# A change to a kernel

A Trainium2 kernel in Tile for eight cores. Each change is traced through the code before it is run; then its result is given, and at the end why.

## The inputs

From the reference program:

~~~python
D_MODEL = 1024
BATCH = 1
SEQ = 512
DEPTH = 1
D_SC = 512
SC_KERNEL = 3
D_POOL = 512
POOL_WINDOWS = (2, 4, 8, 16)
N_POOL_GROUPS = 4
POOL_GROUP = D_POOL // N_POOL_GROUPS
POOL_OUT_GROUP = D_MODEL // N_POOL_GROUPS
D_CONF = 512
CONF_KERNEL = 31
N_DIFF_HEADS = 4
DIFF_HEAD_DIM = 64
D_DIFF_QK = N_DIFF_HEADS * 2 * DIFF_HEAD_DIM
D_DIFF_V = N_DIFF_HEADS * 2 * DIFF_HEAD_DIM
Q_BLOCK = 128
N_BRANCHES = 4
N_IN = 3 * D_SC + D_POOL + 2 * D_CONF + 2 * D_DIFF_QK + D_DIFF_V + N_BRANCHES * D_MODEL
D_FF = 2816
FFN_KERNEL = 3
EPS = 1e-6
kernel_name = "hybrid_parallel_gated_mixers"
_first_inputs = setup_float32
_narrow_inputs = setup_float32
~~~

The reference program's inputs, by name, type and shape, before any split over the cores:

~~~text
x: bfloat16 [1, 512, 1024]
mix_norm: bfloat16 [1, 1024]
w_in: bfloat16 [1, 1024, 8704]
sc_conv: bfloat16 [1, 3, 512]
sc_out: bfloat16 [1, 512, 1024]
pool_w: bfloat16 [1, 4, 128, 256]
pool_scale: bfloat16 [1, 1024]
conf_conv: bfloat16 [1, 31, 512]
conf_conv_b: bfloat16 [1, 512]
conf_ln_g: bfloat16 [1, 512]
conf_ln_b: bfloat16 [1, 512]
conf_out: bfloat16 [1, 512, 1024]
q_norm: bfloat16 [1, 64]
k_norm: bfloat16 [1, 64]
lambda_q1: bfloat16 [1, 64]
lambda_k1: bfloat16 [1, 64]
lambda_q2: bfloat16 [1, 64]
lambda_k2: bfloat16 [1, 64]
diff_subln: bfloat16 [1, 128]
diff_out: bfloat16 [1, 512, 1024]
w_o: bfloat16 [1, 1024, 1024]
ffn_norm: bfloat16 [1, 1024]
ffn_up: bfloat16 [1, 1024, 5632]
ffn_conv: bfloat16 [1, 3, 5632]
ffn_down: bfloat16 [1, 2816, 1024]
~~~

## The kernel

This version passes the check below.

~~~python
import numpy as np
from concourse import bass, mybir
from concourse.libnrt import ArmIdentity
from concourse.kernels.custom_comms.operand import get_peer_info
BF = mybir.dt.bfloat16
FP16 = mybir.dt.float16
F32 = mybir.dt.float32
ALL = ("core_a", "core_b", "hbm")
Q4 = ("core_a", "core_b")
GROUP = [list(range(8))]
ACT = mybir.ActivationFunctionType
OP = mybir.AluOpType
EPS = 1e-6
NEG = -1e30
HALO = 32
OWN = 256
LOC = HALO + OWN
S = 512
def input_shard_spec():
    return {
        "sc_conv": (None, None, Q4),
        "sc_out": (None, None, Q4),
        "pool_w": (None, Q4, None, None),
        "pool_scale": (None, Q4),
        "conf_conv": (None, None, Q4),
        "conf_conv_b": (None, Q4),
        "conf_ln_g": (None, Q4),
        "conf_ln_b": (None, Q4),
        "conf_out": (None, None, Q4),
        "diff_out": (None, None, Q4),
        "ffn_down": (None, ALL, None),
    }
def _cores():
    return {a.logical: a.pa for a in (ArmIdentity(k, n=128) for k in range(128))}
def _bf16(a):
    import ml_dtypes
    return np.ascontiguousarray(a.astype(ml_dtypes.bfloat16))
def _masks():
    out = np.zeros((2, 128, 896), np.float32)
    row = np.arange(128)[:, None]
    for h in range(2):
        for c0, n, r0 in ((0, 384, 0), (384, 512, 128)):
            out[h, :, c0:c0 + 256] = 0.0 if h else -NEG
            out[h, :, c0 + 256:c0 + n] = np.where(np.arange(n - 256)[None] <= row + r0, 0.0, -NEG)
    return out
def _halo():
    out = np.ones((2, 96, 1), np.float32)
    out[0, 0:HALO] = 0.0
    return out
def _bands():
    out = np.zeros((8, 128, 512), np.float32)
    s = np.arange(128)[:, None]
    t = np.arange(128)[None, :]
    for g, w in enumerate((2, 4, 8, 16)):
        inside = (s <= t) & (s > t - w)
        edge = inside / np.minimum(t + 1, w) - (s == t)
        inner = inside / w - (s == t)
        before = (s - 128 > t - w) / w
        for h in range(2):
            o = out[2 * g + h]
            o[:, 0:128] = inner if h else edge
            o[:, 128:256] = inner
            o[:, 256:384] = before
            if h:
                o[0:HALO, 384:512] = before[128 - HALO:]
    return out
def kernel(tc, ins, outs):
    nc = tc.nc
    pid = nc.partition_id()
    q4 = nc.snap(pid // 2)
    half = nc.snap(pid % 2)
    E = mybir.EngineType
    with tc.sbuf_pool(name="sb", bufs=1) as pool, tc.psum_pool(name="ps", bufs=7) as psum:
        with tc.manual_schedule(engines={E.PE, E.DVE, E.Activation, E.Pool, E.SP}):
            _body(tc, nc, pool, psum, ins, outs, pid, q4, half)
def _body(tc, nc, pool, psum, ins, outs, pid, q4, half):
    def sb(shape, name, dt=BF, tag=None):
        return pool.tile(shape, dt, name=name, tag=tag or name)
    def ps():
        return psum.tile([128, 512], F32, name="ps", tag="ps")
    def psb(dt=BF):
        return psum.tile([128, 1024], dt, name="psb", tag="ps")
    mm, tr = nc.tensor.matmul, nc.tensor.transpose
    V, A, P = nc.vector, nc.scalar, nc.gpsimd
    AX = mybir.AxisListType.X
    I32 = mybir.dt.int32
    ident_d = nc.inline_tensor(_bf16(np.eye(128)), name="ident_c")
    masks_d = nc.inline_tensor(_bf16(_masks()), name="masks_c")
    bands_d = nc.inline_tensor(_bf16(_bands()), name="bands_c")
    halo_d = nc.inline_tensor(_halo(), name="halo_c")
    xw = sb([96, 3, 1024], "xw")
    ident = sb([128, 128], "ident")
    hm = sb([96, 1], "hm", F32)
    ones_bf = sb([128, 512], "ones_bf")
    V.memset(ones_bf[:, 0:128], 1.0)
    V.memset(ones_bf[:, 128:], 1.0)
    junk = sb([128, 1024], "junk")
    xin = ins["x"][0]
    nc.sync.dma_start(out=xw[:, 1, :], in_=xin[bass.ds(half * 256 + 64, 96), :])
    nc.gpsimd.dma_start(out=ident[:], in_=ident_d[:, :])
    nc.scalar.dma_start(out=xw[HALO:96, 0, :], in_=xin[bass.ds(half * 256, 64), :])
    A.activation(junk[:, 0:1], ones_bf[:, 0:1], ACT.Sqrt)
    nc.sync.dma_start(out=xw[0:HALO, 0, :], in_=xin[bass.ds(half * 224, HALO), :])
    nc.scalar.dma_start(out=xw[:, 2, :], in_=xin[bass.ds(half * 256 + 160, 96), :])
    nc.scalar.dma_start(out=hm[:], in_=halo_d[bass.ds(half, 1), :, :].rearrange("o p n -> (o p) n"))
    parB = sb([32, 128], "parB")
    V.memset(parB[:], 0.0)
    eps = sb([128, 1], "eps", F32)
    V.memset(eps[:], EPS)
    nhalf = sb([128, 2], "nhalf", F32)
    V.memset(nhalf[:], -0.5)
    qTz = sb([128, 2, 256], "qTz", FP16)
    V.memset(qTz[:], 0.0)
    parA = sb([8, 128], "parA")
    parC = sb([31, 128], "parC")
    parD = sb([10, 128], "parD")
    parK = sb([2, 128], "parK")
    fcv = sb([6, 352], "fcv")
    nc.gpsimd.dma_start(out=parC[:, :], in_=ins["conf_conv"][0])
    nc.gpsimd.dma_start(out=parA[:, :], in_=ins["mix_norm"][0].rearrange("(k p) -> k p", p=128))
    R = {n: i for i, n in enumerate(("conf_conv_b", "conf_ln_g", "conf_ln_b", "diff_subln",
                                     "lambda_q1", "lambda_k1", "lambda_q2", "lambda_k2", "sc_conv"))}
    def prow(eng, n, cols=128, c0=0, rows=1):
        src = ins[n][0] if rows > 1 else ins[n][:, :]
        return eng.dma_start(out=parB[R[n]:R[n] + rows, c0:c0 + cols], in_=src)
    for n in ("conf_conv_b", "lambda_q1", "lambda_k1", "lambda_q2", "lambda_k2"):
        prow(nc.gpsimd, n, 64 if n[0] == "l" else 128)
    chain = []
    def load(out, in_, depth=3):
        d = nc.sync.dma_start(out=out, in_=in_)
        if len(chain) >= depth:
            tc.add_manual_dep(d.ins, chain[-depth].ins.name, mybir.DependencyInfo(mybir.DependencyClass.Sync, mybir.DependencyReason.DATA), reason="pace")
        chain.append(d)
    wz_src = ins["w_in"][0][:, 0:4608].rearrange("(k p) (i q n) -> p k i q n", p=128, i=9, q=4)
    wz = sb([128, 8, 9, 128], "wz")
    slot = {"q": 0, "k": 1, "a": 2, "g": 3, "v": 4, "pool": 5, "b": 6, "c": 7, "x": 8}
    col = {"b": 0, "c": 1, "x": 2, "pool": 3, "a": 4, "g": 5, "q": 6, "k": 7, "v": 8}
    def load_z(n):
        load(out=wz[:, :, slot[n], :], in_=wz_src[:, :, col[n], bass.ds(q4, 1), :], depth=2 if n in "cxb" else 4)
    def wzt(n, k):
        return wz[:, k, slot[n], :]
    masks = sb([128, 896], "masks")
    bands = sb([128, 512], "bands")
    for n in ("q", "k", "g"):
        load_z(n)
    for d in range(2):
        nc.sync.dma_start(out=parK[0:1, 64 * d:64 * d + 64], in_=ins["q_norm"][:, :])
        nc.sync.dma_start(out=parK[1:2, 64 * d:64 * d + 64], in_=ins["k_norm"][:, :])
    for n in ("a", "v", "pool", "c"):
        load_z(n)
    nc.sync.dma_start(out=masks[:], in_=masks_d[bass.ds(half, 1), :, :].rearrange("o p n -> (o p) n"))
    load_z("x")
    load_z("b")
    wg = sb([128, 8, 4, 256], "wg")
    wg_src = ins["w_in"][0][:, 4608:8704].rearrange("(k p) (b q n) -> p k b q n", p=128, b=4, q=4)
    def load_g(b):
        for k in (0, 4):
            load(out=wg[:, k:k + 4, b, :], in_=wg_src[:, k:k + 4, b, bass.ds(q4, 1), :])
    load_g(1)
    nc.sync.dma_start(out=bands[:], in_=bands_d[bass.ds(pid, 1), :, :].rearrange("o p n -> (o p) n"))
    pw = sb([128, 256], "pw")
    nc.sync.dma_start(out=pw[:], in_=ins["pool_w"][0, 0])
    nc.sync.dma_start(out=parD[0:2, :], in_=ins["pool_scale"][0].rearrange("(a p) -> a p", p=128))
    nc.sync.dma_start(out=parD[2:10, :], in_=ins["ffn_norm"][0].rearrange("(k p) -> k p", p=128))
    fc_src = ins["ffn_conv"][0].rearrange("t (g n) -> t g n", g=2)
    wout = {}
    xo = sb([64, 1024], "xo")
    for t, (n, b) in enumerate((("sc_out", 0), ("conf_out", 2), ("diff_out", 3))):
        load_g(b)
        wout[n] = sb([128, 4, 256], n)
        load(out=wout[n][:], in_=ins[n][0].rearrange("(q p) n -> p q n", p=128))
        nc.sync.dma_start(out=fcv[2 * t:2 * t + 2, :], in_=fc_src[t, :, bass.ds(pid * 352, 352)])
    for h in range(2):
        nc.sync.dma_start(out=xo[h * 32:(h + 1) * 32, :], in_=ins["x"][0, bass.ds(pid * 32 + h * 256, 32), :])
    wo = sb([128, 8, 1024], "wo")
    wo_src = ins["w_o"][0].rearrange("(k p) n -> p k n", p=128)
    for n in range(0, 1024, 256):
        for k in (0, 4):
            load(out=wo[:, k:k + 4, n:n + 256], in_=wo_src[:, k:k + 4, n:n + 256], depth=3)
    wup = sb([128, 8, 2, 352], "wup")
    wup_src = ins["ffn_up"][0].rearrange("(k p) (g n) -> p k g n", p=128, g=2)
    FT = [(0, 128), (128, 128), (256, 96)]
    wdn = sb([128, 3, 1024], "wdn")
    def held(d, after):
        tc.add_manual_dep(d.ins, after.ins.name, mybir.DependencyInfo(mybir.DependencyClass.Sync, mybir.DependencyReason.DATA), reason="late")
    def load_wup(parts, after):
        for j, (g, k) in enumerate(parts):
            load(out=wup[:, k:k + 4, g, :], in_=wup_src[:, k:k + 4, g, bass.ds(pid * 352, 352)])
            if j == 0:
                held(chain[-1], after)
    def load_wdn(after):
        for i, (o, n) in enumerate(FT):
            load(out=wdn[0:n, i, :], in_=ins["ffn_down"][0, o:o + n, :])
            if i == 0:
                held(chain[-1], after)
    stall = sb([128, 8, 4], "stall", F32)
    gat = sb([128, 8, OWN], "gat")
    gsc = sb([128, 8, OWN], "gsc")
    gcf = sb([128, 8, OWN], "gcf")
    mrow = [sb([128, 8, 32], f"mrow{a}") for a in range(2)]
    kT = sb([128, 512], "kT", FP16)
    vpeer = sb([128, 2, 128], "vpeer")
    import contextlib
    es = contextlib.ExitStack()
    cc = es.enter_context(tc.collective(replica_groups=GROUP, shared_outs=[t[:] for t in (stall, gsc, gat, gcf, *mrow, kT, vpeer)], sems=8))
    cores = _cores()
    def to_peer(out, in_, sem):
        for arm in tc.SwitchCoreId([mybir.EngineType.Pool], n=128):
            to = get_peer_info(arm.pa, cores[arm.logical ^ 1])
            cc.remote_dma(out, in_, remote_sem=sem, pid=to.peer_pid, routing_id=to.peer_routing_id, dma_engine_mask=to.peer_dma_mask)
    REP = "R p f -> S p R f"
    def rsqrt_pool(out, ssum, mul, n):
        V.tensor_scalar(out, ssum, mul, EPS, OP.mult, OP.add)
        P.tensor_tensor(out, out, nhalf[0:out.shape[0], 0:n], OP.pow)
    warm = psum.tile([128, 512], F32, name="warm", tag="warm", bufs=1)
    def warm_up(n):
        for _ in range(n):
            mm(warm[:], ones_bf[:, 0:128], ones_bf[:], start=True, stop=True)
    warm_up(3)
    ident16 = sb([128, 128], "ident16", FP16)
    V.tensor_copy(ident16[:], ident[:])
    ppA = sb([128, 8], "ppA", F32)
    wcol = sb([128, 31], "wcol")
    parps = psb()
    tr(parps[:, 0:31], parC[:, :], ident[0:31, 0:31])
    warm_up(1)
    tr(parps[:, 32:40], parA[:, :], ident[0:8, 0:8])
    warm_up(2)
    dconv = sb([128, 31, 128], "dconv")
    def diag_pool(j0, n):
        P.affine_select(dconv[:, j0:j0 + n, :], wcol[:, j0:j0 + n].unsqueeze(2).broadcast_to([128, n, 128]),
                        pattern=[[0, n], [1, 128]], compare_op=OP.is_equal, fill=0.0, base=0, channel_multiplier=-1)
    ssum = sb([128, 6], "ssum", F32)
    rstd = sb([128, 3], "rstd", F32)
    junk2 = sb([128, 512], "junk2")
    diag = sb([96, 3, 96], "diag", FP16)
    hL = sb([128, 8, LOC], "hL", FP16)
    hps = [ps() for _ in range(7)] + [warm]
    def squares(t):
        A.activation(junk[0:96, 0:512], xw[:, t, 0:512], ACT.Square, scale=1.0 / 32, accum_out=ssum[0:96, t:t + 1])
        V.tensor_tensor_reduce(junk2[0:96, :], xw[:, t, 512:], xw[:, t, 512:], 1.0 / 1024, EPS, OP.mult, OP.add, ssum[0:96, 3 + t:4 + t])
    def root(t):
        A.activation(rstd[0:96, t:t + 1], ssum[0:96, t:t + 1], ACT.Sqrt, bias=ssum[0:96, 3 + t:4 + t])
    def scaled_identity(t):
        V.reciprocal(rstd[0:96, t:t + 1], rstd[0:96, t:t + 1])
        if t == 0:
            V.tensor_scalar(diag[:, t, :], ident[0:96, 0:96], rstd[0:96, t:t + 1], hm[:, 0:1], OP.mult, OP.mult)
        else:
            V.tensor_scalar(diag[:, t, :], ident[0:96, 0:96], rstd[0:96, t:t + 1], None, OP.mult)
    def transpose_own(t):
        for k in range(8):
            mm(hps[k][:, t * 96:(t + 1) * 96], xw[:, t, k * 128:(k + 1) * 128], diag[:, t, :], start=True, stop=True)
    squares(1)
    root(1)
    squares(0)
    V.tensor_copy(wcol[:], parps[:, 0:31])
    V.tensor_copy(ppA[:], parps[:, 32:40])
    scaled_identity(1)
    root(0)
    squares(2)
    scaled_identity(0)
    root(2)
    scaled_identity(2)
    for t in (1, 0, 2):
        transpose_own(t)
        if t == 1:
            for k in range(2):
                mm(hps[k][:, LOC:512], ones_bf[:, 0:128], ones_bf[:, 0:512 - LOC], start=True, stop=True)
    diag_pool(0, 16)
    diag_pool(16, 15)
    prow(nc.gpsimd, "sc_conv", rows=3)
    for n in ("diff_subln", "conf_ln_g", "conf_ln_b"):
        prow(nc.gpsimd, n)
    for k in range(8):
        if k % 2 == 0:
            V.tensor_scalar(hL[:, k, :], hps[k][:, 0:LOC], ppA[:, k:k + 1], None, OP.mult)
        else:
            A.activation(hL[:, k, :], hps[k][:, 0:LOC], ACT.Copy, scale=ppA[:, k:k + 1])
    kq = ps()
    for t in range(2):
        for k in range(8):
            mm(kq[:, t * 256:(t + 1) * 256], hL[:, k, HALO + t * 128:HALO + (t + 1) * 128],
               wz[:, k, 0:2, :].rearrange("p a b -> p (a b)"), start=k == 0, stop=k == 7)
    ksq = sb([128, 512], "ksq")
    kss = sb([128, 8], "kss", F32)
    krs = sb([128, 8], "krs", F32)
    A.activation(junk[:, 0:1], ones_bf[:, 0:1], ACT.Tanh)
    A.activation(ksq[:], kq[:], ACT.Square)
    V.tensor_reduce(kss[:], ksq[:].rearrange("p (t d) -> p t d", d=64), AX, OP.add)
    aps, gps = ps(), ps()
    NC_ = OWN + 30
    for k in range(8):
        mm(gps[:, 0:NC_], wzt("g", k), hL[:, k, 2:LOC], start=k == 0, stop=k == 7)
    kgps = psb()
    tr(kgps[:, 0:2], parK[:], ident[0:2, 0:2])
    for k in range(8):
        mm(aps[:, 0:NC_], wzt("a", k), hL[:, k, 2:LOC], start=k == 0, stop=k == 7)
    th = sb([128, NC_], "th")
    A.activation(th[:], gps[:, 0:NC_], ACT.Tanh, scale=0.5)
    xv = sb([128, 8], "nx", F32)
    y = sb([128, 8], "ny", F32)
    t_ = sb([128, 8], "nt", F32)
    kqn = sb([128, 512], "kqn", FP16)
    yg = sb([128, NC_], "yg")
    kgc = sb([128, 2], "kgc", F32)
    kg = sb([128, 1], "kg", F32)
    V.tensor_scalar(xv[:], kss[:], 1.0 / 64, EPS, OP.mult, OP.add)
    V.tensor_scalar(t_[:].bitcast(I32), xv[:].bitcast(I32), 1, None, OP.logical_shift_right)
    V.tensor_scalar(y[:].bitcast(I32), t_[:].bitcast(I32), -1.0, float(0x5F3759DF), OP.mult, OP.add)
    NIT = 3
    for it in range(NIT):
        V.tensor_tensor(t_[:], y[:], y[:], OP.mult)
        V.scalar_tensor_tensor(t_[:], t_[:], -0.5, xv[:], OP.mult, OP.mult)
        V.scalar_tensor_tensor(krs[:] if it == NIT - 1 else y[:], t_[:], 1.5, y[:], OP.add, OP.mult)
        if it == 1:
            V.tensor_copy(kgc[:], kgps[:, 0:2])
    V.tensor_scalar(kg[:], kgc[:, 0:1], kgc[:, 1:2], -0.125, OP.mult, OP.mult)
    V.tensor_tensor(kqn[:].rearrange("p (t d) -> p t d", d=64), kq[:].rearrange("p (t d) -> p t d", d=64),
                    krs[:].unsqueeze(2).broadcast_to([128, 8, 64]), OP.mult)
    V.scalar_tensor_tensor(yg[:], th[:], 1.0, aps[:, 0:NC_], OP.add, OP.mult)
    vz = sb([128, 2, 2, 128], "vz")
    def vz_rows(i):
        v_ = ps()
        for t in range(2):
            for k in range(8):
                mm(v_[:, t * 128:t * 128 + 128], hL[:, k, HALO + t * 128:HALO + (t + 1) * 128], wz[:, k, 4 + i, :], start=k == 0, stop=k == 7)
        A.copy(vz[:, i, :, :], v_[:, 0:256].rearrange("p (t n) -> p t n", t=2))
    vz_rows(0)
    to_peer(vpeer[:], vz[:, 0, :, :], cc.sems[6])
    vz_rows(1)
    ktp = psb(FP16)
    for i in range(4):
        tr(ktp[:, i * 128:(i + 1) * 128], kqn[:, i * 128:(i + 1) * 128], ident16[:])
    cps = ps()
    for j in range(16):
        mm(cps[:, 0:OWN], dconv[:, j, :], yg[:, j:j + OWN], start=j == 0, stop=False)
    ktv = ktp[:, 0:512].rearrange("p (t qk n) -> p t qk n", t=2, qk=2)
    V.tensor_scalar(kT[:, 256:512].rearrange("p (t n) -> p t n", t=2), ktv[:, :, 1, :], kg[:, 0:1], None, OP.mult)
    V.tensor_copy(qTz[0:64, 0, :].rearrange("p (t n) -> p t n", t=2), ktv[0:64, :, 0, :])
    V.tensor_copy(qTz[64:128, 1, :].rearrange("p (t n) -> p t n", t=2), ktv[64:128, :, 0, :])
    to_peer(kT[:, 0:256], kT[:, 256:512], cc.sems[5])
    for j in range(16, 31):
        mm(cps[:, 0:OWN], dconv[:, j, :], yg[:, j:j + OWN], start=False, stop=j == 30)
    pp = sb([128, 32], "pp", F32)
    parps = psb()
    tr(parps[:, 0:32], parB[:], ident[0:32, 0:32])
    V.tensor_copy(pp[:], parps[:, 0:32])
    def par(n, i=0, p=128):
        return pp[0:p, R[n] + i:R[n] + i + 1]
    lp = sb([64, 2], "lp")
    V.tensor_tensor(lp[:, 0:1], par("lambda_q1", p=64), par("lambda_k1", p=64), OP.mult)
    V.tensor_tensor(lp[:, 1:2], par("lambda_q2", p=64), par("lambda_k2", p=64), OP.mult)
    yc2 = sb([128, 2 * OWN], "yc2")
    A.activation(yc2[:, 0:OWN], cps[:, 0:OWN], ACT.Identity, bias=par("conf_conv_b"), scale=0.5)
    A.activation(yc2[:, OWN:], yc2[:, 0:OWN], ACT.Square)
    ccps, cxps, cbps = ps(), ps(), ps()
    def sc_mm(p_, n, lo):
        for k in range(8):
            mm(p_[:, 0:LOC - lo], wzt(n, k), hL[:, k, lo:LOC], start=k == 0, stop=k == 7)
    sc_mm(ccps, "c", 30)
    c_sb = sb([128, 258], "c_sb")
    A.copy(c_sb[:], ccps[:, 0:258])
    lps = ps()
    mm(lps[:, 0:2], ones_bf[0:64, 0:128], lp[:], start=True, stop=True)
    le = sb([128, 2], "le", F32)
    A.activation(le[:], lps[:, 0:2], ACT.Exp)
    nlam = sb([128, 1], "nlam", F32)
    V.tensor_scalar(nlam[:], le[:, 1:2], le[:, 0:1], -0.2, OP.subtract, OP.add)
    hzp = ps()
    for k in range(8):
        mm(hzp[0:HALO, 0:128], hL[:, k, 0:HALO], wzt("pool", k), start=k == 0, stop=k == 7)
    zph = sb([HALO, 128], "zph")
    A.copy(zph[:], hzp[0:HALO, 0:128])
    stp = lps
    for i in range(4):
        mm(stp[:, 4 + i:5 + i], yc2[:, i * 128:(i + 1) * 128], ones_bf[:, 0:1], start=True, stop=True)
    st = sb([128, 4], "st", F32)
    V.tensor_copy(st[:], stp[:, 4:8])
    cc.wait_inc(cc.sems[5], 16, acquire=[kT[:, 0:256]])
    cc.remote_dma_broadcast_einops(stall[:], st[:], remote_sem=cc.sems[0], repeat=REP)
    sc_mm(cxps, "x", 30)
    tiles = ((0, 384), (1, 512))
    rl = sb([128, 4], "rl", F32)
    lsum = sb([128, 4], "lsum", F32)
    nmx = sb([128, 4], "nmx", F32)
    p_t = []
    for t, nk in tiles:
        for m in range(2):
            i = t * 2 + m
            sps = ps()
            mm(sps[:, 0:nk], qTz[:, m, t * 128:(t + 1) * 128], kT[:, 0:nk], start=True, stop=True)
            ns = sb([128, nk], f"ns{i}", F32)
            V.tensor_tensor_reduce(ns[:], masks[:, t * 384:t * 384 + nk], sps[:, 0:nk], 1.0, 3.0e38, OP.add, OP.min, nmx[:, i:i + 1])
            p = sb([128, nk], f"p{i}")
            A.activation(p[:], ns[:], ACT.Exp, bias=nmx[:, i:i + 1], scale=-1.0, accum_out=lsum[:, i:i + 1])
            p_t.append(p)
    a_sb = []
    def softmax_out(t, nk):
        V.reciprocal(rl[:, 2 * t:2 * t + 2], lsum[:, 2 * t:2 * t + 2])
        a1 = sb([128, nk], f"a1{t}")
        V.tensor_scalar(a1[:], p_t[2 * t][:], rl[:, 2 * t:2 * t + 1], None, OP.mult)
        a2 = sb([128, nk], f"a2{t}")
        V.tensor_scalar(a2[:], p_t[2 * t + 1][:], rl[:, 2 * t + 1:2 * t + 2], nlam[:, 0:1], OP.mult, OP.mult)
        a = sb([128, nk], f"a{t}")
        V.tensor_tensor(a[:], a1[:], a2[:], OP.add)
        a_sb.append(a)
    softmax_out(*tiles[0])
    softmax_out(*tiles[1])
    cc.wait_inc(cc.sems[6], 16, acquire=[vpeer[:]])
    cc.wait_inc(cc.sems[0], 16, acquire=[stall[:]])
    sc_mm(cbps, "b", 32)
    tot = sb([128, 4], "tot", F32)
    V.tensor_reduce(tot[:], stall[:].rearrange("p (q h) f -> p h f q", h=2)[:, bass.ds(half, 1), :, :], AX, OP.add)
    mv = sb([128, 6], "mv", F32)
    V.tensor_scalar(mv[:, 0:2], tot[:, 0:2], 1.0 / 512, None, OP.mult)
    V.tensor_tensor(mv[:, 2:4], mv[:, 0:2], mv[:, 0:2], OP.mult)
    V.scalar_tensor_tensor(mv[:, 2:4], tot[:, 2:4], 1.0 / 512, mv[:, 2:4], OP.mult, OP.subtract)
    rsqrt_pool(mv[:, 4:6], mv[:, 2:4], 1.0, 2)
    cx = sb([128, 258], "cx")
    V.tensor_tensor(cx[:], c_sb[:], cxps[:, 0:258], OP.mult)
    sc1 = sb([128, OWN], "sc1")
    V.tensor_scalar(sc1[:], cx[:, 2:258], par("sc_conv", 2), None, OP.mult)
    V.scalar_tensor_tensor(mv[:, 2:4], mv[:, 0:2], -1.0, mv[:, 4:6], OP.mult, OP.mult)
    dg = sb([128, 4, 128], "dg")
    for i in range(2):
        V.tensor_scalar(dg[:, i, :], ident[:], mv[:, 4 + i:5 + i], None, OP.mult)
        V.tensor_scalar(dg[:, 2 + i, :], ident[:], mv[:, 2 + i:3 + i], None, OP.mult)
    V.scalar_tensor_tensor(sc1[:], cx[:, 1:257], par("sc_conv", 1), sc1[:], OP.mult, OP.add)
    V.scalar_tensor_tensor(sc1[:], cx[:, 0:256], par("sc_conv", 0), sc1[:], OP.mult, OP.add)
    usc = sb([128, OWN], "usc")
    V.tensor_tensor(usc[:], sc1[:], cbps[:, 0:OWN], OP.mult)
    cc.remote_dma_broadcast_einops(gsc[:], usc[:], remote_sem=cc.sems[1], repeat=REP)
    sg = sb([128, 1], "sg", F32)
    V.tensor_scalar(sg[:], par("diff_subln"), 0.8, None, OP.mult)
    hgb = sb([128, 2], "hgb", F32)
    V.tensor_scalar(hgb[:], pp[:, R["conf_ln_g"]:R["conf_ln_g"] + 2], 0.5, None, OP.mult)
    def gate_mm(b, cols=(0, 1), gp=None):
        gp = gp or ps()
        for a in cols:
            for k in range(8):
                mm(gp[:, a * 256:(a + 1) * 256], wg[:, k, b, a * 128:(a + 1) * 128], hL[:, k, HALO:], start=k == 0, stop=k == 7)
        return gp
    tg = {}
    def gate_act(b, gp):
        t = sb([128, S], f"gt{b}")
        A.activation(t[:], gp[:], ACT.Tanh, scale=0.5)
        tg[b] = t
    g1 = gate_mm(1)
    gate_act(1, g1)
    atps = []
    g0 = None
    for t, nk in tiles:
        atp = psb()
        for j in range(nk // 128):
            tr(atp[:, j * 128:(j + 1) * 128], a_sb[t][:, j * 128:(j + 1) * 128], ident[:])
        atps.append(atp)
        g0 = gate_mm(0, (t,), g0)
    aT = []
    for t, nk in tiles:
        at = sb([128, nk], f"aT{t}")
        A.copy(at[:], atps[t][:, 0:nk])
        aT.append(at)
    ops = ps()
    for t, nk in tiles:
        for j in range(nk // 128):
            mm(ops[:, t * 128:(t + 1) * 128], aT[t][:, j * 128:(j + 1) * 128], vpeer[:, j, :] if j < 2 else vz[:, 0, j - 2, :], start=j == 0, stop=j == nk // 128 - 1)
    mps = ps()
    mm(mps[:], ones_bf[:, 0:128], dg[:].rearrange("p a b -> p (a b)"), start=True, stop=True)
    oss = sb([128, 2], "oss", F32)
    ors = sb([128, 2], "ors", F32)
    ojk = sb([128, 128], "ojk")
    for t in range(2):
        A.activation(ojk[:], ops[:, t * 128:(t + 1) * 128], ACT.Square, accum_out=oss[:, t:t + 1])
    gate_act(0, g0)
    rsqrt_pool(ors[:], oss[:], 1.0 / 128, 2)
    ycn = sb([128, OWN], "ycn")
    V.tensor_tensor(ycn[:], yc2[:, 0:OWN], mps[:, 0:OWN], OP.mult)
    V.tensor_tensor(ycn[:], ycn[:], mps[:, OWN:], OP.add)
    on = sb([128, 2, 128], "on")
    for t in range(2):
        V.tensor_scalar(on[:, t, :], ops[:, t * 128:(t + 1) * 128], ors[:, t:t + 1], None, OP.mult)
    yt = sb([128, OWN], "yt")
    A.activation(yt[:], ycn[:], ACT.Tanh, bias=hgb[:, 1:2], scale=hgb[:, 0:1])
    ya = sb([128, OWN], "ya")
    V.tensor_scalar(ya[:], ycn[:], hgb[:, 0:1], hgb[:, 1:2], OP.mult, OP.add)
    ucf = sb([128, OWN], "ucf")
    V.scalar_tensor_tensor(ucf[:], yt[:], 1.0, ya[:], OP.add, OP.mult)
    cc.remote_dma_broadcast_einops(gcf[:], ucf[:], remote_sem=cc.sems[3], repeat=REP)
    pps = ps()
    mm(pps[:, 0:128], vz[:, 1, 0, :], bands[:, 0:128], start=True, stop=False)
    mm(pps[:, 0:128], zph[:], bands[0:HALO, 384:512], start=False, stop=True)
    mm(pps[:, 128:256], vz[:, 1, 1, :], bands[:, 128:256], start=True, stop=False)
    mm(pps[:, 128:256], vz[:, 1, 0, :], bands[:, 256:384], start=False, stop=True)
    g2 = gate_mm(2)
    gate_act(2, g2)
    upl = sb([128, OWN], "upl")
    A.copy(upl[:], pps[:, 0:256])
    g3 = gate_mm(3, (0,))
    otp = psb()
    for t in range(2):
        tr(otp[:, t * 128:(t + 1) * 128], on[:, t, :], ident[:])
    gate_mm(3, (1,), g3)
    uat = sb([128, OWN], "uat")
    uat_i = A.activation(uat[:], otp[:, 0:OWN], ACT.Copy, scale=sg[:, 0:1])
    load_wup(((0, 0), (1, 0)), uat_i)
    gate_act(3, g3)
    cc.remote_dma_broadcast_einops(gat[:], uat[:], remote_sem=cc.sems[2], repeat=REP)
    for i, g in ((3, gcf), (1, gsc), (2, gat)):
        cc.wait_inc(cc.sems[i], 16, acquire=[g[:]])
    ppD = sb([128, 16], "ppD", F32)
    fcw = sb([128, 3, 8], "fcw", F32)
    V.memset(fcw[:], 0.0)
    parps = psb()
    tr(parps[:, 0:10], parD[:], ident[0:10, 0:10])
    for i, (o, n) in enumerate(FT):
        tr(parps[0:n, 16 + i * 8:16 + i * 8 + 6], fcv[:, o:o + n], ident[0:6, 0:6])
    V.tensor_copy(ppD[:, 0:10], parps[:, 0:10])
    merged = sb([128, S], "merged")
    yps = ps()
    tpl = sb([128, S], "tpl")
    for a in range(2):
        mm(yps[:, a * 256:(a + 1) * 256], pw[:, a * 128:(a + 1) * 128], upl[:], start=True, stop=True)
        V.tensor_scalar(tpl[:, a * 256:(a + 1) * 256], tg[1][:, a * 256:(a + 1) * 256], 1.0, ppD[:, a:a + 1], OP.add, OP.mult)
    V.tensor_tensor(merged[:], tpl[:], yps[:], OP.mult)
    xTo = sb([128, 512], "xTo")
    xtp = psb()
    for k in range(8):
        tr(xtp[:, k * 64:(k + 1) * 64], xo[:, k * 128:(k + 1) * 128], ident[0:64, 0:64])
    A.copy(xTo[:], xtp[:, 0:512])
    A.activation(junk[:, 0:1], ones_bf[:, 0:1], ACT.Sqrt)
    for b, n, g in ((2, "conf_out", gcf), (0, "sc_out", gsc), (3, "diff_out", gat)):
        yps = ps()
        for a in range(2):
            for k in range(4):
                mm(yps[:, a * 256:(a + 1) * 256], wout[n][:, k, a * 128:(a + 1) * 128], g[:, bass.ds(half + 2 * k, 1), :].rearrange("p o f -> p (o f)"), start=k == 0, stop=k == 3)
        m = sb([128, S], f"mb{b}")
        for c in ((0, 512),) if b != 3 else ((0, 256), (256, 512)):
            c = slice(*c)
            V.scalar_tensor_tensor(m[:, c], tg[b][:, c], 1.0, yps[:, c], OP.add, OP.mult)
            merged_i = V.tensor_tensor(merged[:, c], merged[:, c], m[:, c], OP.add)
            if b == 3:
                a = c.start // 256
                cc.remote_dma_broadcast_einops(mrow[a][:], merged[:, c], remote_sem=cc.sems[4 + 3 * a], rearrange="R p (S f) -> S p R f")
    load_wup(((0, 4), (1, 4)), merged_i)
    warm_up(8)
    for a in range(2):
        cc.wait_inc(cc.sems[4 + 3 * a], 16, acquire=[mrow[a][:]])
    es.close()
    V.tensor_copy(fcw[:, 0:2, 0:6], parps[:, 16:32].rearrange("p (a b) -> p a b", b=8)[:, :, 0:6])
    V.tensor_copy(fcw[0:96, 2, 0:6], parps[0:96, 32:38])
    fch = sb([128, 3, 8], "fch", F32)
    V.tensor_scalar(fch[:], fcw[:], 0.5, None, OP.mult)
    x1 = sb([128, 512], "x1")
    x1s = sb([128, 512], "x1s")
    x1g = [sb([128, 8, 32], f"x1g{h}") for h in range(2)]
    rbo = sb([128, 64], "rbo")
    std = sb([128, 64], "std", F32)
    rball = sb([128, 512], "rball")
    h2T = [sb([128, 8, 256], f"h2T{h}", tag=("hL", "dconv")[h]) for h in range(2)]
    def by_half(t, h):
        return t.rearrange("p (k h f) -> p h k f", h=2, f=32)[:, h]
    with tc.collective(replica_groups=GROUP, shared_outs=[t[:] for t in h2T] + [rball[:]], sems=3) as cc:
        sps = ps()
        part = [[ps(), ps()] for _ in range(2)]
        xr = sb([128, 512], "xr", F32)
        def wo_mm(i, a):
            for n in range(4):
                for k in range(4):
                    mm(part[i][a][:, n * 64:(n + 1) * 64], wo[:, 2 * k + a, (4 * i + n) * 128:(4 * i + n + 1) * 128], mrow[a][:, 2 * k:2 * k + 2, :], start=k == 0, stop=k == 3)
        for i in range(2):
            wo_mm(i, 0)
            c = slice(i * 256, i * 256 + 256)
            V.scalar_tensor_tensor(xr[:, c], part[i][0][:, 0:256], 0.5, xTo[:, c], OP.mult, OP.add)
        for i in range(2):
            wo_mm(i, 1)
        for h in range(2):
            for i in range(2):
                c = slice(i * 256, i * 256 + 256)
                V.scalar_tensor_tensor(by_half(x1[:, c], h), by_half(part[i][1][:, 0:256], h), 0.5, by_half(xr[:, c], h), OP.mult, OP.add)
            A.activation(by_half(x1s[:], h), by_half(x1[:], h), ACT.Square)
            V.tensor_tensor(x1g[h][:], by_half(x1[:], h), ppD[:, 2:10].unsqueeze(2).broadcast_to([128, 8, 32]), OP.mult)
            if h == 0:
                cc.remote_dma_broadcast_einops(h2T[0][:], x1g[0][:], remote_sem=cc.sems[0], repeat="R p k f -> S p k (R f)")
        warm_up(2)
        for n in range(8):
            mm(sps[:, 0:64], ones_bf[:, 0:128], x1s[:, n * 64:(n + 1) * 64], start=n == 0, stop=n == 7)
        A.activation(std[:], sps[:, 0:64], ACT.Sqrt, bias=eps[:, 0:1], scale=1.0 / 1024)
        A.activation(junk[:, 0:1], ones_bf[:, 0:1], ACT.Tanh)
        with nc.allow_low_precision(reason="the root is in float32, only the factor is rounded to bf16"):
            rbo_i = V.reciprocal(rbo[:], std[:])
        cc.remote_dma_broadcast_einops(rball[:], rbo[:], remote_sem=cc.sems[2], repeat="R p f -> S p (R f)")
        cc.remote_dma_broadcast_einops(h2T[1][:], x1g[1][:], remote_sem=cc.sems[1], repeat="R p k f -> S p k (R f)")
        load_wdn(rbo_i)
        for t, m in ((h2T[0], 0), (rball, 2), (h2T[1], 1)):
            cc.wait_inc(cc.sems[m], 16, acquire=[t[:]])
    warm_up(10)
    late = sb([128, 9, 1024], "late", tag="wz")
    h2r = [[late[:, k // 4, (k % 4) * 256:(k % 4) * 256 + 256] if h == 0 else late[:, 2 + k // 4, (k % 4) * 256:(k % 4) * 256 + 256] for k in range(8)] for h in range(2)]
    rc = [[sb([128, 8, 4, 32], f"rc{h}{p}") for p in range(2)] for h in range(2)]
    res = [sb([32, 8, 1024], f"res{h}", tag=("wg", "wo")[h]) for h in range(2)]
    es = contextlib.ExitStack()
    cc = es.enter_context(tc.collective(replica_groups=GROUP, shared_outs=[t[:] for t in rc[0] + rc[1] + res], sems=6))
    def norm_rows(h):
        for k in range(8):
            eng = V if h == 0 or k > 5 else P
            eng.tensor_tensor(h2r[h][k].rearrange("p (r f) -> p r f", r=8), h2T[h][:, k, :].rearrange("p (r f) -> p r f", r=8),
                              rball[:].rearrange("p (r h f) -> p h r f", r=8, h=2)[:, h], OP.mult)
    act = [sb([128, 3, 256], f"act{h}") for h in range(2)]
    u_sb = [sb([128, 2, 514], f"u{i}") for i in range(3)]
    for i in range(3):
        V.memset(u_sb[i][:, :, 0:2], 0.0)
    norm_rows(0)
    norm_rows(1)
    def up_mm(i, h):
        o, n = FT[i]
        if (i, h) == (0, 0):
            u = [ps(), ps()]
            for k in range(8):
                for g in range(2):
                    mm(u[g][0:n, 0:256], wup[:, k, g, o:o + n], h2r[h][k], start=k == 0, stop=k == 7)
            return [u[0][0:n, 0:256], u[1][0:n, 0:256]]
        u = ps()
        for g in range(2):
            for k in range(8):
                mm(u[0:n, g * 256:(g + 1) * 256], wup[:, k, g, o:o + n], h2r[h][k], start=k == 0, stop=k == 7)
        return [u[0:n, 0:256], u[0:n, 256:512]]
    tiles_ = {}
    def taps(i, h, ups, before):
        n = FT[i][1]
        lo, hi = h * 256, h * 256 + 256
        u = u_sb[i]
        cv = [sb([128, 256], f"c{i}{g}{h}", tag=f"c{i}{g}") for g in range(2)]
        e = sb([128, 256], f"e{i}{h}", tag=f"e{i}")
        cw = (fch, fcw)
        def first(g):
            A.copy(u[0:n, g, 2 + lo:2 + hi], ups[g])
            A.activation(cv[g][0:n, :], ups[g], ACT.Copy, scale=cw[g][0:n, i, 4 + g:5 + g])
        def tap(g, d):
            V.scalar_tensor_tensor(cv[g][0:n, :], u[0:n, g, d + lo:d + hi], cw[g][0:n, i, 2 * d + g:2 * d + g + 1], cv[g][0:n, :], OP.mult, OP.add)
        first(0)
        if before:
            gate_a(*before)
        first(1)
        A.activation(e[0:n, :], u[0:n, 1, lo:hi], ACT.Copy, scale=fcw[0:n, i, 1:2])
        if (i, h) == (2, 1):
            gate_b(*before)
            tap(0, 1)
            tap(0, 0)
            P.tensor_tensor(cv[1][0:n, :], cv[1][0:n, :], e[0:n, :], OP.add)
            e2 = sb([128, 256], "e2")
            A.activation(e2[0:n, :], u[0:n, 1, 1 + lo:1 + hi], ACT.Copy, scale=fcw[0:n, i, 3:4])
            P.tensor_tensor(cv[1][0:n, :], cv[1][0:n, :], e2[0:n, :], OP.add)
        else:
            tap(0, 1)
            if before:
                gate_b(*before)
            tap(0, 0)
            tap(1, 1)
            V.tensor_tensor(cv[1][0:n, :], cv[1][0:n, :], e[0:n, :], OP.add)
        tiles_[i, h] = cv
    def gate_a(i, h):
        n = FT[i][1]
        t = sb([128, 256], f"ft{i}{h}", tag=f"ft{i}")
        A.activation(t[0:n, :], tiles_[i, h][0][0:n, :], ACT.Tanh)
        tiles_[i, h].append(t)
    def gate_b(i, h):
        n = FT[i][1]
        c0, c1, t = tiles_[i, h]
        V.scalar_tensor_tensor(t[0:n, :], t[0:n, :], 1.0, c0[0:n, :], OP.add, OP.mult)
        (V if (i, h) == (2, 1) else P).tensor_tensor(act[h][0:n, i, :], t[0:n, :], c1[0:n, :], OP.mult)
    dn = [[late[:, 4 + 2 * h + p, :].rearrange("p (a n) -> p a n", a=4) for p in range(2)] for h in range(2)]
    def down_mm(h, p):
        dps = []
        for b in range(2):
            dp = ps()
            for a in range(2):
                n8 = p * 4 + b * 2 + a
                for i, (o, n) in enumerate(FT):
                    mm(dp[:, a * 256:(a + 1) * 256], wdn[0:n, i, n8 * 128:(n8 + 1) * 128], act[h][0:n, i, :], start=i == 0, stop=i == 2)
            dps.append(dp)
        return dps
    def down_send(h, p, dps):
        for b in range(2):
            o = dn[h][p][:, 2 * b:2 * b + 2, :].rearrange("p a n -> p (a n)")
            if b == 0:
                A.copy(o, dps[b][:])
            else:
                V.tensor_copy(o, dps[b][:])
        cc.remote_dma_broadcast_einops(rc[h][p][:], dn[h][p], remote_sem=cc.sems[2 * h + p], rearrange="R p a (S f) -> S p R a f")
    order = [(i, h) for h in range(2) for i in range(3)]
    for j, (i, h) in enumerate(order):
        taps(i, h, up_mm(i, h), order[j - 1] if j else None)
    gate_a(2, 1)
    gate_b(2, 1)
    out_v = outs[0][0].rearrange("(h r f) n -> h f r n", h=2, r=8)
    fo = [sb([32, 1024], f"fo{h}") for h in range(2)]
    def part_sum(h, p):
        cc.wait_inc(cc.sems[2 * h + p], 16, acquire=[rc[h][p][:]])
        op = ps()
        mm(op[:, 0:128], ident[:], x1[:].rearrange("p (k h f) -> p h k f", k=8, h=2)[:, h, 4 * p:4 * p + 4, :], start=True, stop=False)
        for r in range(8):
            mm(op[:, 0:128], ident[:], rc[h][p][:, r, :, :], start=False, stop=r == 7)
        o = sb([128, 128], f"os{h}{p}")
        V.tensor_copy(o[:], op[:, 0:128])
        return o
    def part_rows(h, p, o):
        rp = psb()
        for a in range(4):
            tr(rp[0:32, a * 128:(a + 1) * 128], o[:, a * 32:(a + 1) * 32], ident[:])
        if p == 0:
            A.copy(fo[h][:, 0:512], rp[0:32, 0:512])
        else:
            V.tensor_copy(fo[h][:, 512:1024], rp[0:32, 0:512])
    def send_rows(h):
        cc.remote_dma_broadcast_einops(res[h][:], fo[h][:], remote_sem=cc.sems[4 + h], repeat="R p f -> S p R f")
    def store(h):
        cc.wait_inc(cc.sems[4 + h], 16, acquire=[res[h][:]])
        for b in range(2):
            eng = nc.sync if b == 0 else nc.scalar
            eng.dma_start(out=out_v[h][:, 4 * b:4 * b + 4, :], in_=res[h][:, 4 * b:4 * b + 4, :])
    down_send(0, 0, down_mm(0, 0))
    down_send(0, 1, down_mm(0, 1))
    down_send(1, 0, down_mm(1, 0))
    down_send(1, 1, down_mm(1, 1))
    o0 = [part_sum(0, p) for p in range(2)]
    for p in range(2):
        part_rows(0, p, o0[p])
    send_rows(0)
    warm_up(2)
    o1 = [part_sum(1, p) for p in range(2)]
    for p in range(2):
        part_rows(1, p, o1[p])
    send_rows(1)
    for h in range(2):
        store(h)
    es.close()
~~~

## The check

Each version is built for the chip and then run in the instruction-level simulator with its race detector on. The run must end, and the outputs must be finite and agree with the reference within bounds. A version can fail by a data race, a semaphore race, a deadlock, NaN or inf, wrong values, a read of memory that it has not written, or a refusal by the build. The simulator fills memory that was never written with NaN and refuses most reads of bytes that still belong to an earlier tile. Tile gives a tile its slot at its first write; tiles of one tag take their slots in the order in which the code first writes them, while other ready work may be reordered; a deadlock over slots is found when the kernel is built. The race detector takes semaphore waits and drains, with what follows from them, as order. Queue order serves between TensorE's matmuls and transposes, except in the row-tile case below; on another engine it does not order a compute instruction's write after an earlier compute instruction's read, whatever the distance. It also counts as data races, when nothing orders them, two engines on one PSUM bank and 32-partition quadrant, reads included; two matmuls from different row tiles of one tiling mode into one bank and quadrant; and two Pool instructions in which different Q7 cores both read or both write the same 16 partitions, the cores being counted from each operand's start partition. A wait on an engine's compute instruction covers its earlier compute instructions. Most reads of SBUF or PSUM bytes last written under another tensor's name are refused, padding included.

## Change 1, to the kernel above

~~~diff
--- before.py
+++ after.py
@@ -194,9 +194,9 @@
             if i == 0:
                 held(chain[-1], after)
     stall = sb([128, 8, 4], "stall", F32)
-    gat = sb([128, 8, OWN], "gat")
-    gsc = sb([128, 8, OWN], "gsc")
-    gcf = sb([128, 8, OWN], "gcf")
+    gat = sb([128, 4, OWN], "gat")
+    gsc = sb([128, 4, OWN], "gsc")
+    gcf = sb([128, 4, OWN], "gcf")
     mrow = [sb([128, 8, 32], f"mrow{a}") for a in range(2)]
     kT = sb([128, 512], "kT", FP16)
     vpeer = sb([128, 2, 128], "vpeer")
@@ -208,6 +208,20 @@
         for arm in tc.SwitchCoreId([mybir.EngineType.Pool], n=128):
             to = get_peer_info(arm.pa, cores[arm.logical ^ 1])
             cc.remote_dma(out, in_, remote_sem=sem, pid=to.peer_pid, routing_id=to.peer_routing_id, dma_engine_mask=to.peer_dma_mask)
+    def to_row_half(g, sem):
+        for arm in tc.SwitchCoreId([mybir.EngineType.Pool], n=128):
+            q = arm.logical % 8 // 2
+            to = [get_peer_info(arm.pa, cores[arm.logical ^ x]) for x in (2, 4, 6)]
+            free, masks_ = 0xFFFF, [0, 0, 0]
+            for i, n in ((1, 4), (2, 4), (0, 8)):
+                for b in range(16):
+                    if n and (to[i].peer_dma_mask & free) >> b & 1:
+                        masks_[i] |= 1 << b
+                        free &= ~(1 << b)
+                        n -= 1
+                assert n == 0
+            cc.remote_dma_fused([bass.RemoteDMATransfer(dma_engine_mask=m, srcs=[g[:, q, :]], dsts=[bass.Dst(g[:, q, :], rid=t.peer_routing_id, pnc=t.peer_pid, write_sem=sem.sem)])
+                                 for t, m in zip(to, masks_)])
     REP = "R p f -> S p R f"
     def rsqrt_pool(out, ssum, mul, n):
         V.tensor_scalar(out, ssum, mul, EPS, OP.mult, OP.add)
@@ -264,7 +278,7 @@
     for t in (1, 0, 2):
         transpose_own(t)
         if t == 1:
-            for k in range(2):
+            for k in range(3):
                 mm(hps[k][:, LOC:512], ones_bf[:, 0:128], ones_bf[:, 0:512 - LOC], start=True, stop=True)
     diag_pool(0, 16)
     diag_pool(16, 15)
@@ -353,6 +367,8 @@
     yc2 = sb([128, 2 * OWN], "yc2")
     A.activation(yc2[:, 0:OWN], cps[:, 0:OWN], ACT.Identity, bias=par("conf_conv_b"), scale=0.5)
     A.activation(yc2[:, OWN:], yc2[:, 0:OWN], ACT.Square)
+    def own(g):
+        return g[:, bass.ds(q4, 1), :].rearrange("p o f -> p (o f)")
     ccps, cxps, cbps = ps(), ps(), ps()
     def sc_mm(p_, n, lo):
         for k in range(8):
@@ -427,9 +443,8 @@
         V.tensor_scalar(dg[:, 2 + i, :], ident[:], mv[:, 2 + i:3 + i], None, OP.mult)
     V.scalar_tensor_tensor(sc1[:], cx[:, 1:257], par("sc_conv", 1), sc1[:], OP.mult, OP.add)
     V.scalar_tensor_tensor(sc1[:], cx[:, 0:256], par("sc_conv", 0), sc1[:], OP.mult, OP.add)
-    usc = sb([128, OWN], "usc")
-    V.tensor_tensor(usc[:], sc1[:], cbps[:, 0:OWN], OP.mult)
-    cc.remote_dma_broadcast_einops(gsc[:], usc[:], remote_sem=cc.sems[1], repeat=REP)
+    V.tensor_tensor(own(gsc), sc1[:], cbps[:, 0:OWN], OP.mult)
+    to_row_half(gsc, cc.sems[1])
     sg = sb([128, 1], "sg", F32)
     V.tensor_scalar(sg[:], par("diff_subln"), 0.8, None, OP.mult)
     hgb = sb([128, 2], "hgb", F32)
@@ -483,9 +498,8 @@
     A.activation(yt[:], ycn[:], ACT.Tanh, bias=hgb[:, 1:2], scale=hgb[:, 0:1])
     ya = sb([128, OWN], "ya")
     V.tensor_scalar(ya[:], ycn[:], hgb[:, 0:1], hgb[:, 1:2], OP.mult, OP.add)
-    ucf = sb([128, OWN], "ucf")
-    V.scalar_tensor_tensor(ucf[:], yt[:], 1.0, ya[:], OP.add, OP.mult)
-    cc.remote_dma_broadcast_einops(gcf[:], ucf[:], remote_sem=cc.sems[3], repeat=REP)
+    V.scalar_tensor_tensor(own(gcf), yt[:], 1.0, ya[:], OP.add, OP.mult)
+    to_row_half(gcf, cc.sems[3])
     pps = ps()
     mm(pps[:, 0:128], vz[:, 1, 0, :], bands[:, 0:128], start=True, stop=False)
     mm(pps[:, 0:128], zph[:], bands[0:HALO, 384:512], start=False, stop=True)
@@ -500,11 +514,10 @@
     for t in range(2):
         tr(otp[:, t * 128:(t + 1) * 128], on[:, t, :], ident[:])
     gate_mm(3, (1,), g3)
-    uat = sb([128, OWN], "uat")
-    uat_i = A.activation(uat[:], otp[:, 0:OWN], ACT.Copy, scale=sg[:, 0:1])
+    uat_i = A.activation(own(gat), otp[:, 0:OWN], ACT.Copy, scale=sg[:, 0:1])
     load_wup(((0, 0), (1, 0)), uat_i)
     gate_act(3, g3)
-    cc.remote_dma_broadcast_einops(gat[:], uat[:], remote_sem=cc.sems[2], repeat=REP)
+    to_row_half(gat, cc.sems[2])
     for i, g in ((3, gcf), (1, gsc), (2, gat)):
         cc.wait_inc(cc.sems[i], 16, acquire=[g[:]])
     ppD = sb([128, 16], "ppD", F32)
@@ -532,7 +545,7 @@
         yps = ps()
         for a in range(2):
             for k in range(4):
-                mm(yps[:, a * 256:(a + 1) * 256], wout[n][:, k, a * 128:(a + 1) * 128], g[:, bass.ds(half + 2 * k, 1), :].rearrange("p o f -> p (o f)"), start=k == 0, stop=k == 3)
+                mm(yps[:, a * 256:(a + 1) * 256], wout[n][:, k, a * 128:(a + 1) * 128], g[:, k, :], start=k == 0, stop=k == 3)
         m = sb([128, S], f"mb{b}")
         for c in ((0, 512),) if b != 3 else ((0, 256), (256, 512)):
             c = slice(*c)
@@ -712,9 +725,15 @@
         else:
             V.tensor_copy(fo[h][:, 512:1024], rp[0:32, 0:512])
     def send_rows(h):
-        cc.remote_dma_broadcast_einops(res[h][:], fo[h][:], remote_sem=cc.sems[4 + h], repeat="R p f -> S p R f")
+        for arm in tc.SwitchCoreId([mybir.EngineType.Pool], n=128):
+            r = arm.logical % 8
+            to = get_peer_info(arm.pa, cores[arm.logical - r])
+            m = to.peer_dma_mask
+            while m.bit_count() > 8:
+                m &= m - 1
+            cc.remote_dma(res[h][:, r, :], fo[h][:], remote_sem=cc.sems[4 + h], pid=to.peer_pid, routing_id=to.peer_routing_id, dma_engine_mask=m)
     def store(h):
-        cc.wait_inc(cc.sems[4 + h], 16, acquire=[res[h][:]])
+        cc.wait_inc(cc.sems[4 + h], 64, acquire=[res[h][:]])
         for b in range(2):
             eng = nc.sync if b == 0 else nc.scalar
             eng.dma_start(out=out_v[h][:, 4 * b:4 * b + 4, :], in_=res[h][:, 4 * b:4 * b + 4, :])
@@ -731,6 +750,7 @@
     for p in range(2):
         part_rows(1, p, o1[p])
     send_rows(1)
-    for h in range(2):
-        store(h)
+    with tc.If(pid == 0):
+        for h in range(2):
+            store(h)
     es.close()
~~~

### Trace

1. The hunks in order.
   - `gat`, `gsc`, `gcf` shrink from `[128, 8, OWN]` to `[128, 4, OWN]`.
   - `to_row_half` is new: one fused remote DMA of slot `q` to three cores, on `sems[1]`, `[3]`, `[2]`.
   - The filler matmuls after `transpose_own(1)` go from 2 to 3 banks, adding `hps[2]`.
   - `own(g)` is a view of slot `q4`.
   - `usc`, `ucf`, `uat` vanish; their producers write `own(...)`, followed by `to_row_half`.
   - The matmul reads `g[:, k, :]` instead of `half + 2 * k`.
   - `send_rows` sends `fo[h]` to one core only, and the wait goes from 16 to 64.
   - `store` runs only under `tc.If(pid == 0)`.

2. Shapes and slots. The old read took slot `half + 2k` of 8 senders, for k = 0..3, so only senders with the reader's half were used. The new buffer has slot k for sender `2k + half`. A sender with pid 5 has q = 2 and half = 1. It writes slot 2 locally and sends to logical 5^2=7, 5^4=1 and 5^6=3, all half 1, into their slot 2. Core 1 (q=0) thus gets slot 0 from itself and slots 1, 2, 3 from cores 3, 5, 7. The read `g[:, k, :]` sees all four, in the row order of `wout[n][:, k]`. Values are unchanged.

3. Are all four slots written before the matmul? The own slot is written by `V.tensor_tensor(own(gsc), ...)`, `V.scalar_tensor_tensor(own(gcf), ...)` and `A.activation(own(gat), ...)`. The other three arrive remotely. `cc.wait_inc(cc.sems[i], 16, acquire=[g[:]])` acquires the whole tile, so the matmul depends on it. The acquire also overlaps the local write and the local send's read, which Tile tracks on the same tile name.

4. Does a count of 16 mean that all three arrived? The masks are filled in the order `(1, 4), (2, 4), (0, 8)`: 4 engines to the x=4 peer, 4 to x=6, 8 to x=2. A receiver gets 4 from its x=4 sender, 4 from x=6 and 8 from x=2, since xor is symmetric. That sums to 16. The Trainium skill's DMA page says each participating engine posts a +1 after its own data. Whether a remote transfer follows the mask count rests on the helper. The passing code is consistent with that reading, since `to_peer` from one sender is met by 16. No subset of senders can reach 16, as the total is exactly 16.

5. Can the mask loop fail? `free` starts as 0xFFFF, and the peers' masks are not printed. The `assert n == 0` would stop the build if engines were missing. The full 4+4+8 uses every engine once, so x=2 must accept whatever remains. The lines that decide `peer_dma_mask` are left out.

6. Can a remote write reach a core before its buffer is ready, or hit the local slot? The three tiles stay in `shared_outs` of the same collective. Senders with the reader's half have distinct q, so no remote write targets slot `q4` of the reader. The local write and remote writes are on disjoint bytes, 512 per partition.

7. Are the new operands legal? `own(g)` is a `[128, 256]` bf16 SBUF output with a register offset of a multiple of 512 bytes, so aligned. `V` already takes `bass.ds(half, 1)` on `stall`. `q4` is snapped beside `half` the same way, and nothing narrows its engines. In `to_row_half`, `q = arm.logical % 8 // 2` matches `pid // 2` when logical ids run in groups of eight, as `arm.logical ^ 1` already requires.

8. The added filler matmul: `hps[2][:, 288:512]` takes 224 columns, in a bank where `transpose_own` writes columns 0..287 with `start=True, stop=True`. Its clear of the bank's bits harms nothing, because no group there accumulates. The evacuation reads `hps[k][:, 0:LOC]` only, after the transposes of that bank, so the filler's earlier TensorE write is ordered too.

9. Removed waits. The old broadcasts made each core wait for all eight; now it waits for three. Does something need the other half's progress? `mrow` is still broadcast by all eight and awaited before `es.close()`. The next collective opens with its own shared outs, so reuse of the `hL` and `dconv` slots does not lean on the removed arrivals.

10. `send_rows`. For r = 0..7, the target is `cores[arm.logical - r]`, logical 0 of the group, at `res[h][:, r, :]`. The mask is cut to 8 bits. Eight senders of 8 engines give 64, the new wait. Core 0 also sends to itself into slot 0. A mask under 8 bits would leave the wait short; the `while` line does not exclude it, and the mask's width is not printed. Slots are disjoint, and `fo[h]` has `[32, 1024]` matching `res[h][:, r, :]`.

11. Semaphores on other cores: cores 1..7 receive no remote increments on `sems[4]` and `[5]`, skip the waits inside the `If`, and the join pads their counts. No wait is stranded. On core 0 the wait for 64 orders all increments before `es.close()`. Both stores on `nc.sync` and `nc.scalar` read `res[h]` after the acquire.

12. Output. Only pid 0 now writes `outs[0]`. If each core's own copy were compared, seven would be unwritten and show NaN. Formerly all eight cores stored the same full rows, so each core has a copy. Which copies are compared is not in the printed lines. Gathering all rows to core 0 is coherent with only that copy counting. This remains the largest risk.

13. Space: three tiles lose 2048 bytes each and three 512-byte tiles go. Nothing grows.

14. Weighing. No certain fault was found in data, counts or PSUM. The riskiest new access is the matmul's read of `g[:, k, :]` across a local and three remote writes. `cc.wait_inc(cc.sems[i], 16, acquire=[g[:]])` with 8+4+4 closes it. The open points are the unwritten outputs of cores 1..7 and the mask widths. A pass is the likelier forecast.

Verdict before the run: it passes the check (chance of passing: 68 in 100).

### Result

The version passed the check.

## Why change 1 passed

A near version read memory that it had not written, or went out of bounds:

~~~text
concourse.bass_interp.WorkerFailure: Worker process crashed during simulation: 2 (exit code 1), 3 (exit code 1), 5 (exit code 1), 6 (exit code 1), 7 (exit code 1), 8 (exit code 1)
Worker 2 raised RuntimeError: Attempt to read data for sbuf tensor res0_1593 (id: 131) accessed memory that's potentially conflicting with
- wg_192 (line 78, id: 23)
(The other workers' errors are in this exception's `raised`, and on stderr.)
~~~

From that version to this one:

~~~diff
--- before.py
+++ after.py
@@ -734,7 +734,5 @@
             cc.remote_dma(res[h][:, r, :], fo[h][:], remote_sem=cc.sems[4 + h], pid=to.peer_pid, routing_id=to.peer_routing_id, dma_engine_mask=m)
     def store(h):
-        for arm in tc.SwitchCoreId([mybir.EngineType.Pool], n=128):
-            if arm.logical % 8 == 0:
-                cc.wait_inc(cc.sems[4 + h], 64, acquire=[res[h][:]])
+        cc.wait_inc(cc.sems[4 + h], 64, acquire=[res[h][:]])
         for b in range(2):
             eng = nc.sync if b == 0 else nc.scalar
@@ -753,5 +751,6 @@
         part_rows(1, p, o1[p])
     send_rows(1)
-    for h in range(2):
-        store(h)
+    with tc.If(pid == 0):
+        for h in range(2):
+            store(h)
     es.close()
~~~

The place most easily broken is the store, because `send_rows` now fills `res[h]` on logical core 0 of the group only. On cores 1 to 7 nobody writes it, and its slot is reused: `tag=("wg", "wo")[h]`. The line that keeps this right is `with tc.If(pid == 0):`, which holds both `store(h)` calls, so only the core that receives the rows reads `res[h]`.

The near version kept the count in an arm for `arm.logical % 8 == 0` but ran the two `dma_start` reads on every core. Worker 2 then read `res0`, whose bytes still belonged to `wg`, as its message says. Workers 1 and 4 are not in the list of crashed workers; that worker 1 is core 0 is likely, and why worker 4 is missing is not shown.

On core 0 the reads are ordered by `acquire=[res[h][:]]`. Eight senders with masks cut to 8 engines give 64, the announced total. `cc.wait_inc` only declares the count. The other cores take no arm with that count, and the join pads them, so they do not hang.

The gates hold as well. Each core gets 4 + 4 + 8 = 16 from its three peers of the same half, in slots disjoint from its own.

On a chip. No chip run of this version is shown, and a pass in the simulator leaves that open.

The trace in hindsight. The forecast was right. Steps 2 to 4 decided it for the gates and steps 10 and 11 for the rows, but the risk that the near version shows, a read of unwritten `res[h]` on cores 1 to 7, was not named; step 14 put the riskiest access at `g[:, k, :]`. Step 11 is false in "the wait for 64 orders all increments before `es.close()`": the call executes nothing, and it is the stores reading `res[h]` that wait for 64, with the kernel's end awaiting every announced count. Step 9 errs in the same way where it calls `mrow` awaited before `es.close()`: those calls execute nothing either, and the matmuls reading `mrow`, which do wait, are written after `es.close()`. Step 7 overstates `arm.logical ^ 1`, which needs only pairs of cores and not groups of eight. Steps 5, 10 and 12 rested on unprinted masks and on which copies are compared. The pass settles that the assert held, that the counts met 64 and that core 0's rows suffice for this check.

To carry over. When a broadcast becomes a send to one core, check that every read of the destination, and not only the announced count, is confined to that core, above all where the destination reuses another tile's tag.
